# A change to a kernel

A Trainium2 kernel in raw Bass. Each change is traced through the code before it is run; then its result is given, and at the end why.

## The inputs

From the reference program:

~~~python
D_MODEL = 1024
BATCH = 1
SEQ = 256
DEPTH = 2
EPS = 1e-6
MIX_WIDTH = 512
N_BRANCH = 4
RET_HEADS = 4
RET_DK = MIX_WIDTH // RET_HEADS
RET_DV = MIX_WIDTH // RET_HEADS
RET_CHUNK = 128
ROPE_BASE = 10000.0
CONV_CH = MIX_WIDTH
CONV_WIDTH = 31
GMLP_CH = MIX_WIDTH
GMLP_GROUPS = 4
GMLP_GROUP_CH = GMLP_CH // GMLP_GROUPS
GMLP_CHUNK = 128
SWA_HEADS = 8
SWA_KV_HEADS = 2
SWA_GROUP = SWA_HEADS // SWA_KV_HEADS
SWA_HEAD_DIM = MIX_WIDTH // SWA_HEADS
SWA_WINDOW = 128
SWA_BLOCK = 128
REL_BUCKETS = 32
REL_MAX_DIST = 128
D_FF = ((8 * D_MODEL + 3 * 256 - 1) // (3 * 256)) * 256
RET_COLS = 4 * MIX_WIDTH
CONV_COLS = 2 * CONV_CH
GMLP_COLS = 2 * GMLP_CH
SWA_COLS = (SWA_HEADS + 2 * SWA_KV_HEADS) * SWA_HEAD_DIM
GATE_COLS = N_BRANCH * D_MODEL
IN_COLS = RET_COLS + CONV_COLS + GMLP_COLS + SWA_COLS + GATE_COLS
IN_SPLITS = [RET_COLS, RET_COLS + CONV_COLS, RET_COLS + CONV_COLS + GMLP_COLS,
             RET_COLS + CONV_COLS + GMLP_COLS + SWA_COLS]
N_MEM = 256
def setup_inputs(seed=0):
    out = dict(first_inputs(seed))
    for name, value in second_inputs(seed + 1).items():
        if name != "x":
            out[name + "_2"] = value
    return out
def setup_inputs(seed=0):
    import zlib
    import numpy as np
    out = dict(_drawn_inputs(seed))
    spreads = {}
    factors = {'swa_sinks': 5.183,
     'mem_2': 8.0,
     'attn_norm_2': 8.0,
     'ffn_norm_2': 8.0,
     'mem_norm_2': 8.0,
     'w_mem_kv_2': 8.0,
     'conv_b_2': 8.0,
     'a_w_in_2': 3.767,
     'a_gate_b_2': 8.0,
     'a_cmp_pos_2': 8.0,
     'a_cmp_w1_2': 7.925,
     'a_cmp_b1_2': 26.688,
     'a_cmp_w2_2': 6.07,
     'a_cmp_b2_2': 64.0,
     'b_w_in_2': 6.371,
     'kv_norm_2': 27.069,
     'w_kv_shared_2': 3.378,
     'b_fgate_2': 200.0,
     'final_norm_2': 26.299}
    for name, (base, spread) in spreads.items():
        noise = np.random.default_rng([zlib.crc32(name.encode()), seed]).standard_normal(out[name].shape)
        drawn = base * np.exp(spread * noise) if base else spread * noise
        out[name] = __import__('jax').numpy.asarray(drawn.astype(out[name].dtype))
    for name, factor in factors.items():
        out[name] = (out[name] * factor).astype(out[name].dtype)
    return out
~~~

## The kernel

This version passes the check below. Parts that the changes do not touch are left out, as marked.

~~~python
import math
from contextlib import ExitStack
import numpy as np
# ... lines 4 to 9 stand in the diff
P = 128
D_MODEL = 1024
SEQ = 256
NT = SEQ // P
KT = D_MODEL // P
DEPTH = 2
# ... lines 16 to 21 left out
D_FF = 2816
FF_PANELS = D_FF // 256
FF_KT = D_FF // P
# ... lines 25 to 34 left out
SLOTS = 4
AHEAD = 1
SKEW = 512
PRM_LOADS = 16
# ... lines 39 to 44 stand in the diff
              + ["AA", "AA"]
              + ["AD", "AD"]
# ... lines 47 to 56 left out
U_FF = 47
U_DOWN = 69
L_UNITS = 80
def taken(engine, panel):
    return sum(engine in e for e in PANEL_EVAC[:panel + 1])
# ... lines 62 to 65 left out
U2_UP, U2_DOWN = (20, 69), (42, 91)
N2_ATT, N2_FFN, N2_MEM, N2_KV, N2_B1, N2_POS, N2_END = 0, 16, 32, 48, 56, 60, 92
NORM_ATT, NORM_MEM, NORM_FFN, NORM_FINAL = (0, 3), 1, (2, 4), 5
def taken2(engine, panel):
    return sum(engine in e for e in PANEL2_EVAC[:panel + 1])
# ... lines 71 to 108 left out
class Signal:
    def __init__(self, sem, per, ahead=0):
        self.sem, self.per, self.ahead = sem, per, ahead
    def __call__(self, layer, k):
        return self.sem, layer * self.per + (k + self.ahead)
class Chain:
    def __init__(self, engine, sem):
        self.engine, self.sem, self.n = engine, sem, 0
    def link(self, ins):
        self.mark(ins)
        self.engine.wait_ge(self.sem, self.n)
# ... lines 120 to 127 left out
def build(nc, t, out):
    ctx = ExitStack()
# ... lines 130 to 135 stand in the diff
            return Signal(sem(name), per, ahead)
        scratch = nc.dram_tensor("bias_rows", (8, P * SKEW + TRI), F32, kind="Internal").ap()
        const = {}
        for name, shape in [("ident", [P, P]), ("rope_c", [P, NT, P]), ("rope_s", [P, NT, P]),
                            ("decay", [P, 4, TRI]), ("upper", [P, P])]:
            const[name] = sb(name, shape)
# ... lines 142 to 160 stand in the diff
        kTt = zr[:, 1, 0:2, :]
        yr = zr[:, :, 0, :]
# ... lines 163 to 168 left out
        S = sb("S", [P, 8, TRI])
# ... lines 170 to 173 left out
        prm = sb("prm", [P, R_END])
# ... lines 175 to 201 left out
        for name, shape in [("causal", [P, TRI]), ("rope2_c", [P, NT, HD]), ("rope2_s", [P, NT, HD]),
                            ("cmp_ok", [P, NT, N_CMP]), ("cmp_neg", [P, NT, N_CMP]),
                            ("ropec_c", [N_CMP, HD]), ("ropec_s", [N_CMP, HD])]:
# ... lines 205 to 209 left out
        def piece(flat, start, size, pattern=None, **sizes):
            part = flat[:, start:start + size]
            return part.rearrange(pattern, **sizes) if pattern else part
# ... lines 213 to 219 left out
        tmp_flat = tmp[:, :, :].rearrange("p t d -> p (t d)")
        prm2_raw = tmp[0:N2_END, 0, 0:P]
        cv_raw = tmp[0:44, 1, :].rearrange("p (a c) -> p a c", c=P)
        prm2 = sb("prm2", [P, N2_END])
# ... lines 224 to 255 left out
        xf = piece(gates_flat, 4528, 24, "p (t h) -> p t h", t=NT)
        ef = piece(gates_flat, 4552, 24, "p (t h) -> p t h", t=NT)
        nlf = piece(gates_flat, 4576, 24, "p (t h) -> p t h", t=NT)
        dcum = piece(gates_flat, 4600, 24, "p (t h) -> p t h", t=NT)
# ... lines 260 to 266 stand in the diff
        x_in = sem("x_in")
        rel_in = sem("rel_in")
# ... lines 269 to 272 left out
        w_full = [sig(f"w_full{i}", FILL * L_UNITS // SLOTS) for i in range(SLOTS)]
        unit_done = sig("unit_done", L_UNITS)
# ... lines 275 to 281 stand in the diff
        rsc_psum, rsc_ready, ry_psum, ry_stat = sig("rsc_psum", 4), sig("rsc_ready", 4), sig("ry_psum", 1), sig("ry_stat", 1)
        ry_rstd, rya_ready, rya_psum, ysT_ret = sig("ry_rstd", 1), sig("rya_ready", 1), sig("rya_psum", 1), sig("ysT_ret", 1)
        cu_ready, cu_psum, cuT_ready = sig("cu_ready", 1), sig("cu_psum", 1), sig("cuT_ready", 1)
        cv_ready, cv_psum, cv_stat, cv_rstd = sig("cv_ready", 1), sig("cv_psum", 1), sig("cv_stat", 1), sig("cv_rstd", 1)
# ... lines 286 to 288 left out
        sw_sumsq, sw_rstd, sw_norm, sw_psum = sig("sw_sumsq", 1), sig("sw_rstd", 1), sig("sw_norm", 1), sig("sw_psum", 1)
        sw_qT, sw_kT = sig("sw_qT", 1), sig("sw_kT", 1)
        sw_sc, sw_nm, sw_exp, sw_tr, sw_pT = sig("sw_sc", 8), sig("sw_nm", 8), sig("sw_exp", 8), sig("sw_tr", 8), sig("sw_pT", 8)
        sw_o, sw_sink, sw_esink, sy_ready, sy_psum, ysT_swa = (sig("sw_o", 8), sig("sw_sink", 1), sig("sw_esink", 1),
# ... lines 293 to 299 stand in the diff
        z2_a, z2_d = sem("z2_a"), sem("z2_d")
        kvd_ready = sem("kvd_ready")
# ... lines 302 to 310 left out
        cf_za, cf_zd, cf_tr, cf_tap, cf_cv, cf_silu, cf_uT = (sem(n) for n in ("cf_za", "cf_zd", "cf_tr", "cf_tap", "cf_cv", "cf_silu", "cf_uT"))
# ... lines 312 to 320 left out
        w_out2 = t["w_out"].rearrange("l k c -> (l k) c")
        w_ffi2 = t["w_ffn_in"].rearrange("l k c -> (l k) c")
# ... lines 323 to 328 stand in the diff
        def _(sp):
            sp.dma_start(x[:, :, :], t["x"][0].rearrange("(t p) d -> p t d", p=P)).then_inc(x_in, 16)
            for name, tile in const.items():
                sp.dma_start(tile[tuple(slice(None) for _ in tile.shape)], t[name]).then_inc(const_in, 16)
            sp.dma_start(rel[:, :], t["rel_bias"]).then_inc(rel_in, 16)
            def load(layer, n, pieces):
                sp.wait_ge(*unit_done(layer, n + 1))
                for dst, src in pieces:
                    sp.dma_start(dst, src).then_inc(w_full[n % SLOTS].sem, 16)
# ... lines 338 to 346 left out
            with sp.Fori(0, DEPTH) as l:
# ... lines 348 to 384 left out
                def ff_panel(j, n, count):
                    for k0 in (0, 4):
                        m = n + k0 // 4
                        sp.wait_ge(unit_done.sem, count + k0 // 4 + 1)
                        for dst, src in gate_up(m, w_ffi2, l * D_MODEL, k0 * P, j, D_FF):
                            sp.dma_start(dst, src).then_inc(w_full[m % SLOTS].sem, 16)
# ... lines 391 to 409 left out
            for name, r0, pattern in (("attn_norm_2", N2_ATT, "l (r p) -> (l r) p"), ("ffn_norm_2", N2_FFN, "l (r p) -> (l r) p"),
# ... lines 411 to 413 left out
                sp.dma_start(prm2_raw[r0:r0 + src.shape[0], :], src).then_inc(prm2_in, 16)
# ... lines 415 to 421 left out
            def load_ffn(f):
# ... lines 423 to 427 left out
                with sp.Fori(0, (FF_PANELS - 3) // 2) as i:
                    for b in (2, 3):
                        for a in range(2):
                            m = U2_UP[f] + 2 * b + a
                            sp.wait_ge(unit_done.sem, DEPTH * L_UNITS + m + 1 + i * 4)
                            for dst, src in gate_up(m, w_up2, 0, 4 * P * a, i * 2 + b, D_FF):
                                sp.dma_start(dst, src).then_inc(w_full[m % SLOTS].sem, 16)
# ... lines 435 to 456 left out
            sp.wait_ge(*h_ready(DEPTH, NORM_FINAL + 1))
# ... lines 458 to 460 left out
        def _(g):
# ... lines 462 to 471 left out
            def rsqrt(src, dst, n, scale, done):
                g.sem_inc(hold_g, 1)
                ch.link(nc.gpsimd.tensor_scalar(var[:, 0:n], src, scale, EPS, ALU.mult, ALU.add))
                nc.gpsimd.tensor_tensor(dst, var[:, 0:n], half[:, 0:n], ALU.pow).then_inc(done, 1)
# ... lines 476 to 481 stand in the diff
                g.wait_ge(*ry_stat(l, 1))
                rsqrt(mv[:, :, 1], rs8[:, 0:8], 8, 1.0, ry_rstd.sem)
# ... lines 484 to 487 left out
                for s in range(NT):
                    ch.link(nc.gpsimd.tensor_tensor(tmp[:, s, 0:MIX], tmp[:, s, 0:MIX], lng[:, :], ALU.mult))
                    ins = nc.gpsimd.tensor_tensor(tmp[:, s, 0:MIX], tmp[:, s, 0:MIX], lnb[:, :], ALU.add)
                ins.then_inc(gv_ready.sem, 1)
                g.wait_ge(*sw_sumsq(l, 1))
# ... lines 493 to 502 stand in the diff
            tr = nc.tensor.transpose
            pe.wait_ge(const_in, 16 * len(const))
            pe.sem_inc(unit_done.sem, SLOTS)
            pe.sem_inc(ff_tr.sem, AHEAD)
            pe.wait_ge(rel_in, 16)
            mm(T[3][0:8, 0:TRI], rel[:, :], const["bucket"][:, :], start=True, stop=True).then_inc(brow_psum, 1)
# ... lines 509 to 516 left out
            def rows16(src, done):
                for c in range(8):
                    for s in range(NT):
                        ins = turn(T[c // 2], (c % 2) * SEQ + s * P, src, s, c * P)
                    if c % 2:
                        ins.then_inc(done, 1)
            def multiply(banks, act, k0, weights, first, last):
                for s in range(NT):
                    for kk, w in enumerate(weights):
# ... lines 526 to 531 stand in the diff
                def arrived(n):
                    pe.wait_ge(*w_full[n % SLOTS](l, FILL * (n // SLOTS + 1)))
# ... lines 534 to 538 left out
                def half_panel(q, a, act=of_hT):
                    n = end_of(q) - 2 + a
                    banks = banks_of(q)
# ... lines 542 to 555 left out
                rows16(h, hT_psum.sem)
                pe.wait_ge(*hT_a(l, 1))
                pe.wait_ge(*hT_d(l, 1))
# ... lines 559 to 565 left out
                for i in range(4):
                    q_h, k_h = qkT[:, i // 2, (i % 2) * SEQ:(i % 2 + 1) * SEQ], kTt[:, i // 2, (i % 2) * SEQ:(i % 2 + 1) * SEQ]
                    mm(T[i][:, 0:SEQ], k_h[:, 0:P], q_h, start=True, stop=True)
                    mm(T[i][:, SEQ:TRI], k_h[:, P:SEQ], q_h[:, P:SEQ], start=True, stop=True).then_inc(rsc_psum.sem, 1)
# ... lines 570 to 582 left out
                rows8(mix, T[2:4]).then_inc(cu_psum.sem, 1)
# ... lines 584 to 595 left out
                banks = banks_of(q)
# ... lines 597 to 601 left out
                def scores(i):
# ... lines 603 to 607 left out
                    mm(T[0][:, P:TRI], q_h[:, P:SEQ], k_h, start=True, stop=True).then_inc(sw_sc.sem, 1)
# ... lines 609 to 615 left out
                def values(i):
# ... lines 617 to 622 left out
                    mm(T[3][:, cols], p[:, SEQ:TRI], v[1], start=False, stop=True).then_inc(sw_o.sem, 1)
                for u in range(16):
# ... lines 625 to 644 left out
                    if u == 12:
                        pe.wait_ge(*sy_ready(l, 1))
                        rows8(mix, T[0:2]).then_inc(sy_psum.sem, 1)
# ... lines 648 to 653 left out
                for i, b in enumerate(BRANCH_ORDER):
# ... lines 655 to 662 left out
                    for hf in range(2):
                        q = P_BRANCH + 2 * i + hf
                        n = end_of(q) - 1
                        banks = banks_of(q)
# ... lines 667 to 671 left out
                rows16(mix, mixT_psum.sem)
                pe.wait_ge(*mixT_a(l, 1))
                pe.wait_ge(*mixT_d(l, 1))
                panel(P_OUT)
# ... lines 676 to 692 stand in the diff
                        pe.wait_ge(ff_uT.sem, free)
                    for c in range(2):
# ... lines 695 to 707 stand in the diff
                for u in range(FF_KT // 2):
                    n = U_DOWN + u
                    if u == 0:
# ... lines 711 to 725 stand in the diff
                return ring[:, n % SLOTS, 0:k * cols].rearrange("p (k c) -> p k c", k=k)
            def panel2(q, src, cols=512):
# ... lines 728 to 731 left out
                for a in range(2):
# ... lines 733 to 735 left out
                    multiply(G[2 * (q % 2):2 * (q % 2) + 2], lambda k, s: src[:, k, s * P:(s + 1) * P], 4 * a,
                             [w[:, k, :] for k in range(4)], a == 0, a == 1)
            def normed(k):
# ... lines 739 to 745 stand in the diff
            def turn_pair(bank, half_, src, s, c0):
                return tr(bank[:, half_ * SEQ + s * P:half_ * SEQ + (s + 1) * P], src[:, s, c0:c0 + P], ident[:, :])
# ... lines 748 to 753 left out
            def attention(f, row_terms=None):
                jobs = [j for j, job in enumerate(JOBS) if job[0] == f]
                def scores(j):
                    _, kind, i = JOBS[j]
                    bank = T[j % 2]
# ... lines 759 to 771 left out
                    if fgt:
                        n0, n1 = (nlf[:, s, i:i + 1].to_broadcast([P, P]) for s in range(NT))
# ... lines 774 to 786 left out
                def values(j):
# ... lines 788 to 808 left out
                    mm(G[2 + i // 6][:, cols], p[:, SEQ:TRI], v_h[1], start=False, stop=True).then_inc(at_o, 1)
# ... lines 810 to 816 left out
            def out_and_ffn(f):
# ... lines 818 to 821 left out
                panel2(Q_OUT[f], hT)
                panel2(Q_OUT[f] + 1, hT)
# ... lines 824 to 840 stand in the diff
                    if not first:
                        pe.wait_ge(cf_cv, AHEAD + done + j - 1)
                    for b in range(2):
                        for c in range(2):
# ... lines 845 to 876 stand in the diff
                panel2(q, hT)
            normed(NORM_MEM)
            panel2(2, hT)
# ... lines 880 to 891 left out
            for kv in range(2):
# ... lines 893 to 895 left out
                for ht in range(2):
                    for m in range(16):
# ... lines 898 to 900 left out
                        if ht == 1 and m % 8 == 7:
                            ins.then_inc(unit_done.sem, 1)
# ... lines 903 to 992 left out
            mm(T[3][:, N_MIX:2 * N_MIX], upones[:, P:SEQ], nlf[:, 0, :], start=False, stop=True).then_inc(fg_cum, 1)
# ... lines 994 to 998 left out
        def _(act):
# ... lines 1000 to 1006 stand in the diff
                def norm_sums(k):
# ... lines 1008 to 1011 left out
                def norm_T(k, row):
                    for c in range(4):
                        act.wait_ge(*hT_psum(l, 4 * k + c // 2 + 1))
                        ins = copy(hT[:, c, :], T[c // 2][:, (c % 2) * SEQ:(c % 2 + 1) * SEQ],
                                   scale=prm[:, row + c:row + c + 1])
                    ins.then_inc(hT_a.sem, 1)
# ... lines 1018 to 1046 left out
                for c in range(4):
                    ins = copy(ysT[:, 0, c, :], T[c // 2][:, (c % 2) * SEQ:(c % 2 + 1) * SEQ],
                               scale=prm[:, R_GN + c:R_GN + c + 1])
# ... lines 1050 to 1056 left out
                for u in range(16):
# ... lines 1058 to 1061 left out
                    if u == 0:
                        act.wait_ge(*sw_psum(l, 1))
                        copy(swk[:, :, :], T[2][:, :].rearrange("p (c s) -> p c s", c=2),
                             scale=prm[:, R_KG:R_KG + 1]).then_inc(sw_kT.sem, 1)
# ... lines 1066 to 1086 left out
                for c in range(4):
                    ins = copy(ysT[:, 1, c, :], T[c // 2][:, (c % 2) * SEQ:(c % 2 + 1) * SEQ], ACT.Silu,
                               scale=prm[:, R_CG + c:R_CG + c + 1], bias=prm[:, R_CLB + c:R_CLB + c + 1])
                ins.then_inc(ysT_conv.sem, 1)
                for b in range(2):
# ... lines 1092 to 1099 stand in the diff
                        act.wait_ge(ff_u.sem, free)
                    for s in range(NT):
                        ins = copy(sg[:, parity, s, :], G[2 * parity + s][:, 0:256], ACT.Silu)
# ... lines 1103 to 1119 stand in the diff
                else:
                    act.wait_ge(mem_in, 16)
                    act.wait_ge(*h_ready(DEPTH, k))
                    act.wait_ge(*hT_psum(DEPTH, 4 * k))
# ... lines 1124 to 1126 left out
            def norm_T2(k, outs):
                for c in range(4):
                    act.wait_ge(*hT_psum(DEPTH, 4 * k + c // 2 + 1))
                    for dst, row in outs:
                        ins = copy(dst[:, c, :], T[c // 2][:, (c % 2) * SEQ:(c % 2 + 1) * SEQ],
                                   scale=prm2[:, row + c:row + c + 1])
                ins.then_inc(hT_a.sem, 1)
            def take2(q, dst):
                act.wait_ge(*unit_done(DEPTH, SLOTS + U2_PANEL[q] + 2))
                copy(dst, G[2 * (q % 2)][:, 0:dst.shape[-1]]).then_inc(z2_a, 1)
            def pairs(bank):
                return bank[:, :].rearrange("p (c s) -> p c s", s=SEQ)
            def attention_a(f):
                for j, (layer, kind, i) in enumerate(JOBS):
# ... lines 1141 to 1146 left out
                    if kind == "mem":
                        bank = T[j % 2]
# ... lines 1149 to 1156 left out
            def out_and_ffn_a(f):
                for b in range(2):
# ... lines 1159 to 1166 stand in the diff
                    act.wait_ge(unit_done.sem, units + 2 + j * 2)
                    if not first:
                        act.wait_ge(cf_tr, 2 * done + j * 2 - 2)
                    copy(zcv[:, parity, 0, :], G[2 * parity][:, :]).then_inc(cf_za, 1)
                def tap(j, parity, first=False):
                    if not first:
                        act.wait_ge(cf_uT, done + j - 1)
                    for b in range(2):
                        act.wait_ge(cf_tr, 2 * done + j * 2 + 1 + b)
                        for c in range(2):
                            tile = 22 * b + j * 2 + c
                            ins = copy(accv[:, parity, 2 * b + c, :], T[2 * parity + b][:, c * SEQ:(c + 1) * SEQ], ACT.Identity,
                                       scale=cvp[:, f, 2, bass.ds(tile, 1)], bias=cvp[:, f, 3, bass.ds(tile, 1)])
                        ins.then_inc(cf_tap, 1)
# ... lines 1181 to 1202 stand in the diff
            norm_sums2(NORM_MEM, mem, None)
            for q in range(2):
# ... lines 1205 to 1215 left out
            act.wait_ge(*unit_done(DEPTH, SLOTS + U2_CMP + 4))
# ... lines 1217 to 1225 left out
            copy(qT2[:, 2:4, :], pairs(T[1]), scale=HD ** -0.5).then_inc(turn_a, 1)
            act.wait_ge(turn_psum, 3)
            copy(qmT[:, :, :], pairs(T[1]), scale=HD ** -0.5).then_inc(turn_a, 1)
# ... lines 1229 to 1259 left out
        def _(dve):
            v = nc.vector
            ch = Chain(dve, d_chain)
# ... lines 1263 to 1272 stand in the diff
                def take(q, dst):
                    multiplied(end_of(q))
                    v.tensor_copy(dst, G[2 * (q % 2) + 1][:, 0:dst.shape[-1]]).then_inc(z_d.sem, 1)
# ... lines 1276 to 1280 left out
                def norm_T(k, row):
                    for c in range(4, 8):
                        dve.wait_ge(*hT_psum(l, 4 * k + c // 2 + 1))
                        ins = v.tensor_scalar(hT[:, c, :], T[c // 2][:, (c % 2) * SEQ:(c % 2 + 1) * SEQ],
                                              prm[:, row + c:row + c + 1], None, ALU.mult)
                    ins.then_inc(hT_d.sem, 1)
# ... lines 1287 to 1393 left out
                for u in range(16):
# ... lines 1395 to 1401 left out
                    if 1 <= u <= 8:
# ... lines 1403 to 1406 left out
                        dve.sem_inc(hold_d, 1)
                        for a, cols in enumerate((slice(0, P), slice(P, TRI))):
                            ins = v.tensor_tensor_reduce(out=S[:, i, cols], in0=T[0][:, cols], in1=bias[:, i, cols],
                                                         scale=1.0, scalar=sinks[:, i:i + 1], op0=ALU.add, op1=ALU.max,
# ... lines 1411 to 1413 left out
                    if u == 10:
                        ch.link(v.tensor_tensor(es[:, 0:8, :], nm[:, 0:8, :],
                                                sinks[:, :].unsqueeze(2).to_broadcast([P, 8, 2]), ALU.add))
                        dve.sem_inc(sw_sink.sem, 1)
                    if u < 11:
                        taps(3 * u, 3 * u + 3)
                    if u == 11:
# ... lines 1421 to 1431 left out
                        dve.sem_inc(cv_ready.sem, 1)
# ... lines 1433 to 1466 left out
                for hf in range(2):
# ... lines 1468 to 1470 left out
                    for s in range(NT):
                        ins = v.tensor_tensor(x[:, s, cols], x[:, s, cols], G[2 * (q % 2) + s][:, :], ALU.add)
                    ins.then_inc(z_d.sem, 1)
# ... lines 1474 to 1480 stand in the diff
                        dve.wait_ge(ff_tr.sem, free)
                    for s in range(NT):
# ... lines 1483 to 1493 stand in the diff
                        cols = slice(hf * 512, (hf + 1) * 512)
                        ins = v.tensor_tensor(x[:, s, cols], x[:, s, cols], G[2 * s + hf][:, :], ALU.add)
                ins.then_inc(x_new.sem, 1)
                ch.restart()
            def norm_rows2(k, src=x):
                dve.wait_ge(*rstd_ready(DEPTH, k + 1))
# ... lines 1500 to 1502 left out
            def norm_T2(k, outs):
                for c in range(4, 8):
                    dve.wait_ge(*hT_psum(DEPTH, 4 * k + c // 2 + 1))
                    for dst, row in outs:
                        ins = v.tensor_scalar(dst[:, c, :], T[c // 2][:, (c % 2) * SEQ:(c % 2 + 1) * SEQ],
                                              prm2[:, row + c:row + c + 1], None, ALU.mult)
                ins.then_inc(hT_d.sem, 1)
            def take2(q, dst):
                dve.wait_ge(*unit_done(DEPTH, SLOTS + U2_PANEL[q] + 2))
                v.tensor_copy(dst, G[2 * (q % 2) + 1][:, 0:dst.shape[-1]]).then_inc(z2_d, 1)
# ... lines 1513 to 1534 left out
            def attention_d(f):
                jobs = [j for j, job in enumerate(JOBS) if job[0] == f]
                def maxima(j):
                    _, kind, i = JOBS[j]
                    bank, p = T[j % 2], S4[:, j % 4, :]
# ... lines 1540 to 1549 left out
                    else:
                        for s, cols in enumerate((slice(0, P), slice(P, TRI))):
                            ins = v.tensor_tensor_reduce(out=p[:, cols], in0=bank[:, cols], in1=c2["causal"][:, cols],
                                                         scale=1.0, scalar=-3e38, op0=ALU.add, op1=ALU.max,
# ... lines 1554 to 1587 left out
            def out_and_ffn_d(f):
# ... lines 1589 to 1592 left out
                for hf in range(2):
                    q = Q_OUT[f] + hf
                    dve.wait_ge(*unit_done(DEPTH, SLOTS + U2_PANEL[q] + 2))
                    cols = slice(hf * 512, (hf + 1) * 512)
                    for s in range(NT):
                        ins = v.tensor_tensor(x[:, s, cols], x[:, s, cols], G[2 * (q % 2) + s][:, :], ALU.add)
                    ins.then_inc(z2_d, 1)
# ... lines 1600 to 1606 stand in the diff
                    dve.wait_ge(unit_done.sem, units + 2 + j * 2)
                    if not first:
                        dve.wait_ge(cf_tr, 2 * done + j * 2 - 2)
                    v.tensor_copy(zcv[:, parity, 1, :], G[2 * parity + 1][:, :]).then_inc(cf_zd, 1)
                def conv(j, parity):
                    ch.restart()
                    mark = [0] * 4
                    for k in (1, 0):
                        for a in range(4):
                            b, c = a // 2, a % 2
                            if k == 1 and c == 0:
                                dve.wait_ge(cf_tap, 2 * done + j * 2 + 1 + b)
# ... lines 1619 to 1623 left out
                            ins = v.scalar_tensor_tensor(acc, T[2 * parity + b][:, c * SEQ:(c + 1) * SEQ - d],
                                                         cvp[:, f, k, bass.ds(tile, 1)], acc, ALU.mult, ALU.add)
                            mark[a] = ch.mark(ins)
                    dve.wait_ge(ch.sem, ch.n)
# ... lines 1628 to 1635 stand in the diff
                take_up(2, 0)
                conv(1, 1)
# ... lines 1638 to 1650 left out
                dve.wait_ge(*unit_done(DEPTH, SLOTS + U2_DOWN[f] + FF_KT // 2))
# ... lines 1652 to 1694 left out
            for kv in range(2):
                for g2 in range(2):
                    base = u2[:, 2 * kv + g2, :]
# ... lines 1698 to 1798 left out
~~~

## The check

Each version is built for the chip and then run in the instruction-level simulator with its race detector on. The run must end, and the outputs must be finite and agree with the reference within bounds. A version can fail by a data race, a semaphore race, a deadlock, NaN or inf, wrong values, a read of memory that it has not written, or a refusal by the build. The simulator fills memory that was never written with NaN and refuses most reads of bytes that still belong to an earlier tile.

## Change 1, to the kernel above

~~~diff
--- before.py
+++ after.py
@@ -4,6 +4,7 @@
 import concourse.bass as bass
 from concourse import mybir
 F32 = mybir.dt.float32
+F32R = mybir.dt.float32r
 ALU = mybir.AluOpType
 ACT = mybir.ActivationFunctionType
 AX = mybir.AxisListType
@@ -39,6 +40,9 @@
 SLOT_W = 2048
 LOADS = 2
 FILL = 16 * LOADS
+HALF_W = SLOT_W // 2
+HI_SLOTS = 4
+FFN_UNITS = 3 * FF_PANELS
 R_N1, R_GN, R_CB, R_CG, R_CLB, R_BS, R_N2, R_QG, R_KG, R_END = 0, 8, 12, 16, 20, 24, 28, 36, 37, 38
 PANEL_EVAC = (["AD", "AD", "AD", "AA"]
               + ["AD", "AA"]
@@ -130,6 +134,9 @@
     with ctx:
         def sb(name, shape):
             return ctx.enter_context(nc.sbuf_tensor(name, shape, F32))
+        def under(name, shape):
+            with nc.sbuf_tensor(name, shape, F32R) as tensor:
+                return tensor
         def sem(name):
             return ctx.enter_context(nc.semaphore(name))
         def sig(name, per, ahead=0):
@@ -142,19 +149,24 @@
         ident, decay, upper = const["ident"], const["decay"], const["upper"]
         x = sb("x", [P, NT, D_MODEL])
         h = sb("h", [P, NT, D_MODEL])
+        hT_lo = under("hT_lo", [P, KT, SEQ])
         hT = sb("hT", [P, KT, SEQ])
+        w_lo = under("w_lo", [P, SLOTS, SLOT_W])
         ring = sb("ring", [P, SLOTS, SLOT_W])
         tmp = sb("tmp", [P, NT, D_MODEL])
+        w_hi = under("w_hi", [P, HI_SLOTS, HALF_W])
         zr = sb("zr", [P, NT, 4, MIX])
         zc = sb("zc", [P, NT, 2, MIX])
+        hT_hi = under("hT_hi", [P, KT, SEQ])
         zg = sb("zg", [P, NT, 2, MIX])
         zs = sb("zs", [P, NT, 768])
+        uT_hi = under("uT_hi", [P, FF_KT, SEQ])
         gates = sb("gates", [P, NT, 4, D_MODEL])
         gates_flat = gates[:, :, :, :].rearrange("p t n d -> p (t n d)")
-        uT = gates_flat[:, 0:FF_KT * SEQ].rearrange("p (f s) -> p f s", s=SEQ)
         const["bucket"] = gates_flat[0:32, 6656:6656 + TRI]
         const["window"] = gates_flat[0:8, 7040:7040 + TRI]
         vrow = gates_flat[0:8, 7808:7808 + TRI]
+        uT_lo = under("uT_lo", [P, FF_KT, SEQ])
         ysT = sb("ysT", [P, 4, 4, SEQ])
         mix = sb("mix", [P, NT, D_MODEL])
         qkT = zr[:, 0, 0:2, :]
@@ -260,7 +272,7 @@
         upones = piece(gates_flat, 4624, SEQ)
         rsums = piece(gates_flat, 4896, 48, "p (a h t) -> p a h t", a=2, t=NT)
         zcv = piece(zc_flat, 0, 2048, "p (a t c) -> p a t c", a=2, t=NT)
-        accv = piece(mix[:, :, :].rearrange("p t d -> p (t d)"), 0, 2048, "p (a c s) -> p a c s", a=2, c=4)
+        accv = piece(tmp_flat, 0, 2048, "p (a c s) -> p a c s", a=2, c=4)
         G = [ctx.enter_context(nc.psum_tensor(f"G{i}", [P, 512], F32)) for i in range(4)]
         T = [ctx.enter_context(nc.psum_tensor(f"T{i}", [P, 512], F32)) for i in range(4)]
         const_in = sem("const_in")
@@ -275,7 +287,8 @@
         prm_in = sig("prm_in", 16 * PRM_LOADS)
         prm_psum, prm_ready = sig("prm_psum", 1), sig("prm_ready", 1)
         x_new, sumsq, rstd_ready, h_ready = sig("x_new", 2), sig("sumsq", 2), sig("rstd_ready", 2), sig("h_ready", 2)
-        hT_psum, hT_a, hT_d = sig("hT_psum", 8), sig("hT_a", 2), sig("hT_d", 2)
+        hT_psum, hT_a, hT_d = sig("hT_psum", 8), sig("hT_a", 1), sig("hT_d", 2)
+        hT_hi_ready = sig("hT_hi_ready", KT)
         z_a = sig("z_a", taken("A", 99))
         z_d = sig("z_d", taken("D", 99))
         rot_ready, rqk_psum, qT_ready, kT_ready = sig("rot_ready", 1), sig("rqk_psum", 4), sig("qT_ready", 1), sig("kT_ready", 1)
@@ -293,7 +306,9 @@
                                                                sig("sy_ready", 1), sig("sy_psum", 1), sig("ysT_swa", 1))
         mixT_psum, mixT_a, mixT_d = sig("mixT_psum", 4), sig("mixT_a", 1), sig("mixT_d", 1)
         ff_sg, ff_u, ff_tr, ff_uT = [sig(n, FF_PANELS, AHEAD) for n in ("ff_sg", "ff_u", "ff_tr", "ff_uT")]
-        ff_o = sig("ff_o", 1)
+        ff_hi = sig("ff_hi", FF_PANELS, AHEAD)
+        w_hi_ready, w_lo_ready = sem("w_hi_ready"), sem("w_lo_ready")
+        first_used = sem("first_used")
         d_chain, a_chain, g_chain = sem("d_chain"), sem("a_chain"), sem("g_chain")
         c2_in, mem_in, prm2_in, hold_d, hold_g = sem("c2_in"), sem("mem_in"), sem("prm2_in"), sem("hold_d"), sem("hold_g")
         prm2_psum, prm2_ready = sem("prm2_psum"), sem("prm2_ready")
@@ -323,6 +338,10 @@
         w_ffo2 = t["w_ffn_out"].rearrange("l k c -> (l k) c")
         def rows(w, r0, k, c0, w_cols):
             return w[bass.ds(r0, k * P), :].rearrange("(k p) c -> p k c", p=P)[:, :, bass.ds(c0, w_cols)]
+        def hi_half(n, b):
+            return w_hi[:, (2 * n + b) % HI_SLOTS, :]
+        def half_of(buffer, n, b):
+            return buffer[:, n % SLOTS, b * HALF_W:(b + 1) * HALF_W]
         def slot(i, k):
             return ring[:, i % SLOTS, :].rearrange("p (k c) -> p k c", k=k)
         @block.sync
@@ -476,6 +495,18 @@
             def norm(layer, k):
                 g.wait_ge(*sumsq(layer, k + 1))
                 rsqrt(ss[:, :], rstd[:, :], NT, 1.0 / D_MODEL, rstd_ready.sem)
+            def split_lo(n, before):
+                for b in range(2):
+                    g.wait_ge(w_hi_ready, before + b + 1)
+                    g.sem_inc(hold_g, 1)
+                    nc.gpsimd.tensor_tensor(half_of(w_lo, n, b), half_of(ring, n, b), hi_half(n, b).bitcast(F32),
+                                            ALU.subtract).then_inc(w_lo_ready, 1)
+            def ffn_lo(n0, start):
+                with g.Fori(0, (FFN_UNITS - 2) // 4) as i:
+                    for u in range(2, 6):
+                        split_lo(n0 + u, start + i * 8 + 2 * u)
+                for u in range(2 + (FFN_UNITS - 2) // 4 * 4, FFN_UNITS):
+                    split_lo(n0 + u, start + 2 * u)
             g.wait_ge(half_ready, 1)
             with g.Fori(0, DEPTH) as l:
                 norm(l, 0)
@@ -493,10 +524,20 @@
                 rsqrt(ssw[:, 0:20], rs8[:, 0:20], 20, 1.0 / HD, sw_rstd.sem)
                 g.wait_ge(*cv_stat(l, 1))
                 rsqrt(mv[:, 0:2, 1], rs8[:, 0:2], 2, 1.0, cv_rstd.sem)
+                for u in range(2):
+                    split_lo(U_FF + u, l * (2 * FFN_UNITS) + 2 * u)
                 norm(l, 1)
+                ffn_lo(U_FF, l * (2 * FFN_UNITS))
                 ch.restart()
             for k in range(NORM_FINAL + 1):
+                if k in NORM_FFN:
+                    f = NORM_FFN.index(k)
+                    start = (DEPTH + f) * 2 * FFN_UNITS
+                    for u in range(2):
+                        split_lo(U2_UP[f] + u, start + 2 * u)
                 norm(DEPTH, k)
+                if k in NORM_FFN:
+                    ffn_lo(U2_UP[f], start)
         @block.tensor
         def _(pe):
             mm = nc.tensor.matmul
@@ -526,6 +567,31 @@
                         ins = mm(banks[s][:, 0:w.shape[-1]], act(k0 + kk, s), w,
                                  start=first and kk == 0, stop=last and kk == len(weights) - 1)
                 ins.then_inc(unit_done.sem, 1)
+            def three(bank, act, k, s, hi, lo, first, last):
+                a_hi, a_lo = (a[:, k, s * P:(s + 1) * P] for a in act)
+                mm(bank, a_hi, hi, start=first, stop=False)
+                mm(bank, a_hi, lo, start=False, stop=False)
+                return mm(bank, a_lo, hi, start=False, stop=last)
+            def multiply_split(banks, n, before, k0, first, last):
+                for b in range(2):
+                    pe.wait_ge(w_lo_ready, before + b + 1)
+                    for s in range(NT):
+                        for kk in range(2):
+                            cols = slice(kk * 512, (kk + 1) * 512)
+                            ins = three(banks[s][:, :], (hT_hi, hT_lo), k0 + 2 * b + kk, s,
+                                        hi_half(n, b)[:, cols], half_of(w_lo, n, b)[:, cols],
+                                        first and b + kk == 0, last and b + kk == 2)
+                    ins.then_inc(unit_done.sem if b else first_used, 1)
+            def down_unit(n, u, before):
+                for b in range(2):
+                    k = 2 * u + b
+                    pe.wait_ge(w_lo_ready, before + b + 1)
+                    for s in range(NT):
+                        for hf in range(2):
+                            cols = slice(hf * 512, (hf + 1) * 512)
+                            ins = three(G[2 * s + hf][:, :], (uT_hi, uT_lo), k, s, hi_half(n, b)[:, cols],
+                                        half_of(w_lo, n, b)[:, cols], k == 0, k == FF_KT - 1)
+                    ins.then_inc(unit_done.sem if b else first_used, 1)
             def of_hT(k, s):
                 return hT[:, k, s * P:(s + 1) * P]
             with pe.Fori(0, DEPTH) as l:
@@ -676,17 +742,12 @@
                 panel(P_OUT + 1)
                 pe.wait_ge(*h_ready(l, 2))
                 rows16(h, hT_psum.sem)
-                pe.wait_ge(*hT_a(l, 2))
                 pe.wait_ge(*hT_d(l, 2))
-                def ff_panel(parity, n, fill, j):
+                def ff_panel(parity, n, halves, j):
                     if j is not None:
                         pe.wait_ge(ff_u.sem, j)
                     for a in range(2):
-                        m = n + a
-                        pe.wait_ge(w_full[m % SLOTS].sem, fill + FILL * ((n + a) // SLOTS))
-                        w = slot(m, 4)
-                        multiply(G[2 * parity:2 * parity + 2], of_hT, 4 * a, [w[:, k, :] for k in range(4)],
-                                 a == 0, a == 1)
+                        multiply_split(G[2 * parity:2 * parity + 2], n + a, halves + 2 * a, 4 * a, a == 0, a == 1)
                 def ff_turn(parity, done, free):
                     pe.wait_ge(ff_u.sem, done)
                     if free is not None:
@@ -695,13 +756,13 @@
                         for s in range(NT):
                             ins = turn(T[parity], c * SEQ + s * P, uu[:, parity, :, :], s, c * P)
                     ins.then_inc(ff_tr.sem, 1)
-                layer_fill = l * (FILL * L_UNITS // SLOTS) + FILL
+                start = l * (2 * FFN_UNITS)
                 panels_before = l * FF_PANELS + AHEAD
-                ff_panel(0, U_FF, layer_fill, None)
+                ff_panel(0, U_FF, start, None)
                 with pe.Fori(0, FF_PANELS // 2) as i:
-                    ff_panel(1, U_FF + 2, layer_fill + i * FILL, panels_before + i * 2)
+                    ff_panel(1, U_FF + 2, start + i * 8 + 4, panels_before + i * 2)
                     ff_turn(0, panels_before + i * 2 + 1, panels_before + i * 2)
-                    ff_panel(0, U_FF + 4, layer_fill + i * FILL, panels_before + i * 2 + 1)
+                    ff_panel(0, U_FF + 4, start + i * 8 + 8, panels_before + i * 2 + 1)
                     ff_turn(1, panels_before + i * 2 + 2, panels_before + i * 2)
                 ff_turn(0, panels_before + FF_PANELS, panels_before + FF_PANELS - 1)
                 pe.wait_ge(*ff_u(l, FF_PANELS))
@@ -711,15 +772,7 @@
                         pe.wait_ge(*ff_uT(l, FF_PANELS - 1))
                     if u == FF_KT // 2 - 1:
                         pe.wait_ge(*ff_uT(l, FF_PANELS))
-                    arrived(n)
-                    w = slot(n, 2)
-                    for s in range(NT):
-                        for kk in range(2):
-                            for hf in range(2):
-                                k = 2 * u + kk
-                                ins = mm(G[2 * s + hf][:, :], uT[:, k, s * P:(s + 1) * P],
-                                         w[:, kk, hf * 512:(hf + 1) * 512], start=k == 0, stop=k == FF_KT - 1)
-                    ins.then_inc(unit_done.sem, 1)
+                    down_unit(n, u, start + 2 * (U_DOWN - U_FF + u))
             def arrived2(n):
                 pe.wait_ge(*w_full[n % SLOTS](DEPTH, FILL * (n // SLOTS + 1)))
             def unit2(n, k, cols):
@@ -739,7 +792,8 @@
                 pe.wait_ge(*h_ready(DEPTH, k + 1))
                 rows16(h, hT_psum.sem)
             def have_hT(k):
-                pe.wait_ge(*hT_a(DEPTH, k + 1))
+                if k not in NORM_FFN:
+                    pe.wait_ge(*hT_a(DEPTH, sum(i not in NORM_FFN for i in range(k + 1))))
                 pe.wait_ge(*hT_d(DEPTH, k + 1))
             def twice(cols):
                 return cols.unsqueeze(1).to_broadcast([P, 2, HD])
@@ -824,17 +878,13 @@
                 normed(NORM_FFN[f])
                 have_hT(NORM_FFN[f])
                 done = f * FF_PANELS
-                def up(j, parity, n, count):
+                def up(j, parity, n, halves):
                     pe.wait_ge(cf_za, done + j - 1)
                     pe.wait_ge(cf_zd, done + j - 1)
-                    up_units(parity, n, count)
-                def up_units(parity, n, count):
+                    up_units(parity, n, halves)
+                def up_units(parity, n, halves):
                     for a in range(2):
-                        m = n + a
-                        pe.wait_ge(w_full[m % SLOTS].sem, count + FILL * (m // SLOTS + 1))
-                        w = slot(m, 4)
-                        multiply(G[2 * parity:2 * parity + 2], of_hT, 4 * a, [w[:, k, :] for k in range(4)],
-                                 a == 0, a == 1)
+                        multiply_split(G[2 * parity:2 * parity + 2], n + a, halves + 2 * a, 4 * a, a == 0, a == 1)
                 def channels(j, parity, first=False):
                     pe.wait_ge(cf_za, done + j + 1)
                     pe.wait_ge(cf_zd, done + j + 1)
@@ -845,32 +895,24 @@
                             for s in range(NT):
                                 ins = turn(T[2 * parity + b], c * SEQ + s * P, zcv[:, parity, :, :], s, (2 * b + c) * P)
                         ins.then_inc(cf_tr, 1)
-                base = DEPTH * FILL * L_UNITS // SLOTS
+                start = (DEPTH + f) * 2 * FFN_UNITS
                 n = U2_UP[f]
-                up_units(0, n, base)
-                up_units(1, n + 2, base)
+                up_units(0, n, start)
+                up_units(1, n + 2, start + 4)
                 channels(0, 0, True)
                 with pe.Fori(0, (FF_PANELS - 3) // 2) as i:
-                    up(i * 2 + 2, 0, n + 4, base + i * FILL)
+                    up(i * 2 + 2, 0, n + 4, start + 8 + i * 8)
                     channels(i * 2 + 1, 1)
-                    up(i * 2 + 3, 1, n + 6, base + i * FILL)
+                    up(i * 2 + 3, 1, n + 6, start + 12 + i * 8)
                     channels(i * 2 + 2, 0)
-                up(10, 0, n + 20, base)
+                up(10, 0, n + 20, start + 40)
                 channels(9, 1)
                 channels(10, 0)
                 for u in range(FF_KT // 2):
                     if u == 0 or u >= 8:
                         pe.wait_ge(cf_uT, done + (8 if u == 0 else u + 1))
                     n = U2_DOWN[f] + u
-                    arrived2(n)
-                    w = slot(n, 2)
-                    for s in range(NT):
-                        for kk in range(2):
-                            for hf in range(2):
-                                k = 2 * u + kk
-                                ins = mm(G[2 * s + hf][:, :], uT[:, k, s * P:(s + 1) * P],
-                                         w[:, kk, hf * 512:(hf + 1) * 512], start=k == 0, stop=k == FF_KT - 1)
-                    ins.then_inc(unit_done.sem, 1)
+                    down_unit(n, u, start + 2 * (2 * FF_PANELS + u))
             normed(NORM_ATT[0])
             have_hT(NORM_ATT[0])
             for q in range(2):
@@ -1000,7 +1042,18 @@
             def copy(dst, src, func=ACT.Copy, **more):
                 return nc.scalar.activation(dst, src, func, **more)
             act.sem_inc(ff_sg.sem, AHEAD)
-            act.sem_inc(ff_uT.sem, AHEAD)
+            act.sem_inc(ff_hi.sem, AHEAD)
+            def split_hi(n, filled, used=None, done=None):
+                act.wait_ge(w_full[n % SLOTS].sem, filled)
+                for b in range(2):
+                    if used is not None:
+                        act.wait_ge(unit_done.sem if b else first_used, done if b else used)
+                    copy(hi_half(n, b), half_of(ring, n, b)).then_inc(w_hi_ready, 1)
+            def norm_hi(layer, k, gains, row, before):
+                for c in range(KT):
+                    act.wait_ge(*hT_psum(layer, 4 * k + c // 2 + 1))
+                    copy(hT_hi[:, c, :], T[c // 2][:, (c % 2) * SEQ:(c % 2 + 1) * SEQ],
+                         scale=gains[:, row + c:row + c + 1]).then_inc(hT_hi_ready.sem, 1)
             with act.Fori(0, DEPTH) as l:
                 def multiplied(n):
                     act.wait_ge(*unit_done(l, SLOTS + n))
@@ -1092,8 +1145,18 @@
                     act.wait_ge(*mixT_psum(l, b + 1))
                     ins = copy(hT[:, 2 * b:2 * b + 2, :], T[b][:, :].rearrange("p (c s) -> p c s", c=2), scale=0.5)
                 ins.then_inc(mixT_a.sem, 1)
+                layer_fill = l * (FILL * L_UNITS // SLOTS)
+                def ff_split(u, more=0):
+                    n = U_FF + u
+                    if u < 2:
+                        split_hi(n, layer_fill + FILL * (n // SLOTS + 1))
+                        return
+                    split_hi(n, layer_fill + more * (FILL // SLOTS) + FILL * (n // SLOTS + 1),
+                             l * FFN_UNITS + more + (u - 1), l * L_UNITS + more + (SLOTS + n - 1))
+                ff_split(0)
+                ff_split(1)
                 norm_sums(1)
-                norm_T(1, R_N2)
+                norm_hi(l, 1, prm, R_N2, 0)
                 def ff_silu(parity, units, free):
                     act.wait_ge(unit_done.sem, units)
                     if free is not None:
@@ -1103,17 +1166,25 @@
                     ins.then_inc(ff_sg.sem, 1)
                 def ff_take(parity, done, j):
                     act.wait_ge(ff_tr.sem, done)
-                    copy(uT[:, bass.ds(j * 2, 2), :], T[parity][:, :].rearrange("p (c s) -> p c s", c=2)
-                         ).then_inc(ff_uT.sem, 1)
+                    copy(uT_hi[:, bass.ds(j * 2, 2), :], T[parity][:, :].rearrange("p (c s) -> p c s", c=2)
+                         ).then_inc(ff_hi.sem, 1)
                 units = l * L_UNITS + (SLOTS + U_FF)
                 before = l * FF_PANELS + AHEAD
+                ff_split(2)
+                ff_split(3)
                 ff_silu(0, units + 2, None)
                 with act.Fori(0, FF_PANELS // 2) as i:
+                    ff_split(4, i * 4)
+                    ff_split(5, i * 4)
                     ff_silu(1, units + i * 4 + 4, before + i * 2)
                     ff_take(0, before + i * 2 + 1, i * 2)
+                    ff_split(6, i * 4)
+                    ff_split(7, i * 4)
                     ff_silu(0, units + i * 4 + 6, before + i * 2 + 1)
                     ff_take(1, before + i * 2 + 2, i * 2 + 1)
                 ff_take(0, before + FF_PANELS, FF_PANELS - 1)
+                for u in range(2 * FF_PANELS + 2, FFN_UNITS):
+                    ff_split(u)
             def norm_sums2(k, src, new):
                 if new:
                     act.wait_ge(*x_new(DEPTH, new))
@@ -1159,8 +1230,18 @@
                     act.wait_ge(oT_psum, 4 * f + b + 1)
                     ins = copy(hT[:, 2 * b:2 * b + 2, :], pairs(T[b]))
                 ins.then_inc(oT_a, 1)
+                def up_split(u, more=0):
+                    n = U2_UP[f] + u
+                    filled = FILL * (DEPTH * L_UNITS // SLOTS + n // SLOTS + 1)
+                    if u < 2:
+                        split_hi(n, filled)
+                        return
+                    split_hi(n, more * (FILL // SLOTS) + filled, more + ((DEPTH + f) * FFN_UNITS + u - 1),
+                             more + (DEPTH * L_UNITS + SLOTS + n - 1))
+                up_split(0)
+                up_split(1)
                 norm_sums2(NORM_FFN[f], x, 2 + 2 * f)
-                norm_T2(NORM_FFN[f], [(hT, N2_FFN + 8 * f)])
+                norm_hi(DEPTH, NORM_FFN[f], prm2, N2_FFN + 8 * f, 8 * f)
                 done = f * FF_PANELS
                 units = DEPTH * L_UNITS + SLOTS + U2_UP[f]
                 def take_up(j, parity, first=False):
@@ -1181,22 +1262,34 @@
                 def silu(j, parity):
                     act.wait_ge(cf_cv, AHEAD + done + j + 1)
                     copy(accv[:, parity, 0:2, :], accv[:, parity, 0:2, :], ACT.Silu).then_inc(cf_silu, 1)
+                up_split(2)
+                up_split(3)
                 take_up(0, 0, True)
+                up_split(4)
+                up_split(5)
                 take_up(1, 1, True)
                 tap(0, 0, True)
+                up_split(6)
+                up_split(7)
                 take_up(2, 0)
                 tap(1, 1, True)
                 silu(0, 0)
                 with act.Fori(0, (FF_PANELS - 3) // 2) as i:
+                    up_split(8, i * 4)
+                    up_split(9, i * 4)
                     take_up(i * 2 + 3, 1)
                     tap(i * 2 + 2, 0)
                     silu(i * 2 + 1, 1)
+                    up_split(10, i * 4)
+                    up_split(11, i * 4)
                     take_up(i * 2 + 4, 0)
                     tap(i * 2 + 3, 1)
                     silu(i * 2 + 2, 0)
                 tap(10, 0)
                 silu(9, 1)
                 silu(10, 0)
+                for u in range(2 * FF_PANELS + 2, FFN_UNITS):
+                    up_split(u)
             norm_sums2(NORM_ATT[0], x, 1)
             act.wait_ge(prm2_ready, 1)
             norm_T2(NORM_ATT[0], [(hT, N2_ATT)])
@@ -1263,10 +1356,18 @@
             dve.wait_ge(x_in, 16)
             dve.sem_inc(x_new.sem, 1)
             dve.sem_inc(ff_u.sem, AHEAD)
+            dve.sem_inc(ff_uT.sem, AHEAD)
             dve.sem_inc(cf_cv, AHEAD)
             dve.wait_ge(brow_psum, 1)
             v.tensor_tensor(vrow[:, :], T[3][0:8, 0:TRI], const["window"][:, :], ALU.add).then_inc(brow_ready, 1)
             dve.wait_ge(const_in, 16 * len(const))
+            def norm_lo(layer, k, gains, row, before):
+                for c in range(KT):
+                    dve.wait_ge(*hT_hi_ready(layer, before + c // 2 * 2 + 2))
+                    ins = v.scalar_tensor_tensor(hT_lo[:, c, :], T[c // 2][:, (c % 2) * SEQ:(c % 2 + 1) * SEQ],
+                                                 gains[:, row + c:row + c + 1], hT_hi[:, c, :].bitcast(F32),
+                                                 ALU.mult, ALU.subtract)
+                ins.then_inc(hT_d.sem, 1)
             with dve.Fori(0, DEPTH) as l:
                 def multiplied(n):
                     dve.wait_ge(*unit_done(l, SLOTS + n))
@@ -1474,7 +1575,7 @@
                 dve.wait_ge(*z_d(l, taken("D", P_OUT + 1)))
                 dve.sem_inc(x_new.sem, 1)
                 norm_rows(1)
-                norm_T(1, R_N2)
+                norm_lo(l, 1, prm, R_N2, 0)
                 def ff_hidden(parity, done, free):
                     dve.wait_ge(ff_sg.sem, done)
                     if free is not None:
@@ -1483,11 +1584,18 @@
                         ins = v.tensor_tensor(uu[:, parity, s, :], sg[:, parity, s, :],
                                               G[2 * parity + s][:, 256:512], ALU.mult)
                     ins.then_inc(ff_u.sem, 1)
+                def ff_lo(parity, done, j):
+                    dve.wait_ge(ff_hi.sem, done)
+                    v.tensor_tensor(uT_lo[:, bass.ds(j * 2, 2), :], T[parity][:, :].rearrange("p (c s) -> p c s", c=2),
+                                    uT_hi[:, bass.ds(j * 2, 2), :].bitcast(F32), ALU.subtract).then_inc(ff_uT.sem, 1)
                 before = l * FF_PANELS + AHEAD
                 ff_hidden(0, before + 1, None)
                 with dve.Fori(0, FF_PANELS // 2) as i:
                     ff_hidden(1, before + i * 2 + 2, before + i * 2)
+                    ff_lo(0, before + i * 2 + 1, i * 2)
                     ff_hidden(0, before + i * 2 + 3, before + i * 2 + 1)
+                    ff_lo(1, before + i * 2 + 2, i * 2 + 1)
+                ff_lo(0, before + FF_PANELS, FF_PANELS - 1)
                 multiplied(L_UNITS)
                 for s in range(NT):
                     for hf in range(2):
@@ -1600,7 +1708,7 @@
                 dve.wait_ge(z2_d, taken2("D", Q_OUT[f] + 1))
                 dve.sem_inc(x_new.sem, 1)
                 norm_rows2(NORM_FFN[f])
-                norm_T2(NORM_FFN[f], [(hT, N2_FFN + 8 * f)])
+                norm_lo(DEPTH, NORM_FFN[f], prm2, N2_FFN + 8 * f, 8 * f)
                 done = f * FF_PANELS
                 units = DEPTH * L_UNITS + SLOTS + U2_UP[f]
                 def take_up(j, parity, first=False):
@@ -1628,8 +1736,10 @@
                     dve.sem_inc(cf_cv, 1)
                 def hidden(j, parity):
                     dve.wait_ge(cf_silu, done + j + 1)
-                    v.tensor_tensor(uT[:, bass.ds(j * 2, 2), :], accv[:, parity, 0:2, :], accv[:, parity, 2:4, :],
-                                    ALU.mult).then_inc(cf_uT, 1)
+                    u, hi = accv[:, parity, 0:2, :], uT_hi[:, bass.ds(j * 2, 2), :]
+                    ch.link(v.tensor_tensor(u, u, accv[:, parity, 2:4, :], ALU.mult))
+                    ch.link(v.tensor_copy(hi, u))
+                    v.tensor_tensor(uT_lo[:, bass.ds(j * 2, 2), :], u, hi.bitcast(F32), ALU.subtract).then_inc(cf_uT, 1)
                 take_up(0, 0, True)
                 take_up(1, 1, True)
                 conv(0, 0)
~~~

### Trace

1. Hunks in diff order.
- `F32R`, `HALF_W` = 1024, `HI_SLOTS` = 4 and `FFN_UNITS` = 33 are added.
- `under` allocates an F32R tensor and releases it at once, so the next `sb` starts at the same address: `hT_lo`/`hT`, `w_lo`/`ring`, `w_hi`/`zr`, `hT_hi`/`zg`, `uT_hi`/`gates`, `uT_lo`/`ysT`+`mix`.
- `accv` moves from `mix` to `tmp`.
- Semaphores: `hT_a` goes to 1 per layer; `hT_hi_ready`, `ff_hi`, `w_hi_ready`, `w_lo_ready` and `first_used` are new; `ff_o` goes.
- Gpsimd gains `split_lo` and `ffn_lo`.
- PE gains `three`, `multiply_split` and `down_unit`, and loses its `w_full` waits in the FFNs.
- ACT gains `split_hi` and `norm_hi`.
- DVE gains `norm_lo`, `ff_lo` and a three-step `hidden`.

2. Sizes in floats per partition. `hT_lo` 8·256 = 2048, equal to `hT`. `w_lo` 8192, equal to `ring`. `w_hi` 4096, equal to `zr` (2·4·512). `hT_hi` 2048, equal to `zg`. `uT_hi` 22·256 = 5632, inside `gates` (8192). `uT_lo` 5632, inside `ysT` 4096 + `mix` 2048 = 6144. No overlay reaches past its named hosts. `accv` fills the 2048 of `tmp`; `uT_lo` covers `mix`, which explains the move. No lasting space is added.

3. Operand rules. Every matmul operand in `three` is an F32R tensor whose writer also writes it as F32R. The lo operations on DVE read one PSUM input (`T`) and one SBUF input; the Trainium skill allows at most one tensor input from PSUM on VectorE. Gpsimd touches SBUF only. PSUM output stays F32, 512 columns, one bank. Nothing illegal is visible.

4. Flags and indices. In `multiply_split`, start needs `first and b + kk == 0` and stop needs `b + kk == 2`; that is k=0 and k=7 of each bank, with only the first of three products starting. Half b of a slot holds k rows 2b and 2b+1, 512 columns each, matching `k0 + 2 * b + kk`. In `down_unit` half b is one row of 1024, k = 2u+b, started at k=0 and stopped at 21. The sum hi·hi + hi·lo + lo·hi approximates the product closely.

5. Does reuse of `w_hi` race? Unit n uses slots (2n)%4 and (2n+1)%4, so n+2 reuses them. `ff_split(u)` waits `first_used` ≥ 33l+u-1, which unit u-2's first half makes true, and `unit_done` ≥ 80l+4+n-1 = 80l+n+3, which is unit n-2 done. For u=2, n=49: 1 and 52 at l=0; unit 47 brings 4+48 = 52. Inside the loop `more` adds 4 to both and `more * 8` = 32 = FILL to the fill. Gpsimd's read of the old half came before PE's through `w_lo_ready`. Ordered.

6. Is in-place `w_lo` over `ring` safe? ACT reads the half, increments `w_hi_ready`; Gpsimd waits `before + b + 1`, then writes the same addresses elementwise. SP reloads only after `unit_done`, which PE raises after its last read of half 1; PE matmuls complete in program order. Closed.

7. Counts on Gpsimd. `ffn_lo` runs 7 trips of u=2..5, giving 2..29, then 30, 31, 32. Trip 6, u=5: start+48+10 = 58, which is unit 29. Slots repeat with period 4. PE: panel trips `start + i*8 + 4` and `+8`; i=4 gives 36 and 40, units 18 and 20; down starts at start+44. Stage two: 0, 4, 8+8i, 12+8i, 40, then start+44. All agree with 66 per FFN.

8. Can the layer FFN deadlock? ACT does splits 0 and 1 before `norm_sums(1)`; unit 47 loads once unit 43 is done, and P_OUT's evacuation is DVE's. Gpsimd does the same two before `norm(l, 1)`. Then splits 2, 3 need units 0, 1, whose inputs exist. Trip 0: splits 4, 5 need units 2, 3; PE's panel 1 wait on `ff_u` ≥ 1 is met by AHEAD. `silu(1)`, then `ff_take(0)` needs turn 0, which needs `ff_u` 2 from panel 0's earlier silu. Splits 6, 7 need panel 2, whose splits 4, 5 are done. The last trip issues 22 and 23, needing units 20 and 21. The remaining 24..32 need only down progress. It moves.

9. `ff_uT` now comes from DVE, initial increment included. PE's turn of panel 2i waits panel 2i-1's lo, done at the end of DVE's trip i-1; that needs `ff_hi` from the take before it. DVE reads `T` only after ACT's read, and PE rewrites `T` only after `ff_uT`. No bank meeting. Down u=0 waits ten panels, u=10 waits eleven.

10. `norm_hi`/`norm_lo`: DVE waits `before + c//2*2 + 2`, so both halves of a bank are copied by ACT before DVE reads it. In stage two `before` is 8f, matching eight increments per FFN. PE dropped `hT_a(l, 2)`, yet `hT_d` follows DVE's wait on ACT, so `hT_hi` is covered. `hT_lo` overwrites `hT` only after transposes that PE issued behind the panels reading it.

11. `hT_a` numbering in stage two: k=0, 1, 3 give 1, 2, 3 through `sum(i not in NORM_FFN ...)`, and `norm_T2` increments once at each. With base DEPTH·1 = 2 the layers contribute exactly 2. Consistent on the printed lines.

12. Stage-two ACT order: splits 4, 5 need units 2, 3, issued by PE without waits on evacuation; 6, 7 follow `tap(0)` and need panel 2, for which `cf_za`, `cf_zd` ≥ done+1 hold. Loop trip 0: split 8 needs unit 6, panel 3, which precedes `channels(2)`; 10, 11 need panel 4, issued after `channels(2)`, whose `cf_cv` wait needs conv 0 only. Trip 3 gives 20..23, with unit 20 from `up(10, ...)` after `channels(8)`. No cycle.

13. `hidden`: three dependent DVE operations. Two `ch.link` calls wait for each result before the next reads it, so the relaxed pipeline is covered; `cf_uT` rides on the last. `tap` for panel j waits `done + j - 1`, so panel j-2 has left `accv`. `Chain.restart` and the middle of DVE's loop are left out; `conv` does begin with `ch.restart()`, which resets the count each panel.

14. Overwritten hosts. `zr`, `zg`, `ysT`, `mix` and `gates` are written after `mixT_psum` or later, when PE has consumed the branch data. Which stage-two tensors sit in `zr`, `zg` or `ysT`, and where `sg` and `uu` sit, is in left-out lines. In stage two `tmp` was staging for `prm2_raw` and `cv_raw`; `norm_T2` follows the `prm2_ready` wait, and any PE read of them precedes `channels`.

15. Weighing. Every count, slot and wait printed agrees, and no certain fault was found. The riskiest new access is Gpsimd's in-place `w_lo` write over `ring`, closed by `g.wait_ge(w_hi_ready, before + b + 1)` and SP's `unit_done` wait. The remaining risk is an unseen tensor under `w_hi` or `hT_hi` that must outlive an FFN, and a builder rule on released tensors. The forecast is a pass.

Verdict before the run: it passes the check (chance of passing: 73 in 100).

### Result

The version passed the check.

## Why change 1 passed

A near version failed with a data race:

~~~text
PsumBankConflict: PSUM bank conflict (core 0): DVE READ(T0) and the earlier Activation READ(T0) both use PSUM bank 4, partitions 0-31, and nothing orders them: the earlier instruction is Activation instruction #88 and engine DVE is only synchronized with Activation instructions through #87.
Prior Instruction I-6061 : ACT Activation wait:S[hT_psum]>=R[Activation_tmp_5967] out=[dt.float32r@hT_hi_set+256:[[2048, 128], [1, 256]]] in=[dt.float32@T0_set+256:[[512, 128], [1, 256]], 0, dt.float32@prm_set+29:[[38, 128], [1, 1]], 0] func=ActivationFunctionType.Copy  update:S[hT_hi_ready]++1
[cut]
~~~

From that version to this one:

~~~diff
--- before.py
+++ after.py
@@ -1364,5 +1364,5 @@
             def norm_lo(layer, k, gains, row, before):
                 for c in range(KT):
-                    dve.wait_ge(*hT_hi_ready(layer, before + c + 1))
+                    dve.wait_ge(*hT_hi_ready(layer, before + c // 2 * 2 + 2))
                     ins = v.scalar_tensor_tensor(hT_lo[:, c, :], T[c // 2][:, (c % 2) * SEQ:(c % 2 + 1) * SEQ],
                                                  gains[:, row + c:row + c + 1], hT_hi[:, c, :].bitcast(F32),
~~~

The place where the near version broke is the new pair of readers of one PSUM bank. In `norm_hi`, ACT copies `T[c // 2]`, two values of c per bank, and increments `hT_hi_ready` once per c. In `norm_lo`, DVE reads the same bank again. `dve.wait_ge(*hT_hi_ready(layer, before + c // 2 * 2 + 2))` makes c=0 and c=1 both wait for 2, c=2 and c=3 for 4, and so on to 8. ACT has therefore finished both halves of a bank before DVE touches it.

The near version waited for `before + c + 1`. For c=0 that is 1, which covers the data in `hT_hi[:, 0, :]` but not ACT's next copy. The message fits: Activation #88 writes `hT_hi_set+256` from `T0_set+256` with `prm_set+29`, that is `R_N2` = 28 plus c=1, and DVE is synchronized only through #87. DVE's read is of T0, likely the c=0 one.

The message supplies the deciding rule: two engines on one bank and the same partitions must be ordered, reads against reads included. The Trainium skill's PSUM page says the same per bank and quadrant, with `PSUM_COLLISION` on the chip. The near version on a chip: not run.

The trace in hindsight. Step 10 decided it: it named the `c//2*2+2` wait and said that ACT copies both halves of a bank before DVE reads it, which is the line the near version lacked.

Step 3 is false in "The lo operations on DVE read one PSUM input": the one in `hidden` subtracts `hi.bitcast(F32)` from `u`, both in SBUF, so it has no PSUM input.

Step 8 is false in "need only down progress": each `split_hi` also waits on `w_full`.

The pass settles, for the simulator only, step 14's doubt about tensors under `w_hi` or `hT_hi`, and, for the build, step 15's about a builder rule on released tensors. Steps 13 and 14 rested partly on left-out lines.

To carry over. When a second engine is added as a reader of a PSUM bank, make its wait cover every access the first engine makes to that bank and the same partitions that is not ordered after the second engine's read, not only the one that produces the element it needs.
